# A change to a kernel

A Trainium2 kernel in raw Bass. Each change is traced through the code before it is run; then its result is given, and at the end why.

## The inputs

From the reference program:

~~~python
D_MODEL = 1024
BATCH = 1
SEQ = 512
DEPTH = 2
GRID_W = 64
CTX_LEN = 256
HEAD_DIM = 64
A_HEADS = 8
A_KV_HEADS = 2
B_HEADS = 8
WIN_R = 8
WIN_C = 16
C_HEADS = 4
C_DK = 128
C_DV = 128
CONV_K = 5
CHUNK = 64
Q_BLOCK = 128
D_FF = 4 * D_MODEL
N_BRANCH = 3
ROPE_BASE = 10000.0
EPS = 1e-6
A_Q = A_HEADS * HEAD_DIM
A_KV = A_KV_HEADS * HEAD_DIM
B_W = B_HEADS * HEAD_DIM
C_K = C_HEADS * C_DK
C_V = C_HEADS * C_DV
BRANCH_W = A_Q
IN_SPLITS = (A_Q, A_KV, A_KV, B_W, B_W, B_W, 2 * C_K + C_V, C_V, 2 * C_HEADS, 2 * C_HEADS, N_BRANCH * D_MODEL)
IN_OFFSETS = [int(o) for o in np.cumsum(IN_SPLITS)[:-1]]
N_IN = sum(IN_SPLITS)
F32 = jnp.float32
kernel_name = 'hybrid_dit_gqa_natten_gdelta'
_drawn_inputs = setup_inputs
def setup_inputs(seed: int = 0) -> dict:
    key = jax.random.key(seed)
    ks = jax.random.split(key, 24)
    def nrm(k, shape, scale):
        return scale * jax.random.normal(k, shape, F32)
    def gain(k, shape):
        return 1.0 + 0.02 * jax.random.normal(k, shape, F32)
    dt = jnp.exp(jax.random.uniform(ks[10], (DEPTH, 2, C_HEADS), F32, math.log(1e-3), math.log(1e-1)))
    return {
        'x': nrm(ks[0], (BATCH, SEQ, D_MODEL), 1.0),
        'c': nrm(ks[1], (BATCH, D_MODEL), 1.0),
        'ctx': nrm(ks[2], (BATCH, CTX_LEN, D_MODEL), 1.0),
        'c_ctx': nrm(ks[3], (D_MODEL,), 1.0),
        'w_mod': nrm(ks[4], (DEPTH, D_MODEL, 6 * D_MODEL), 0.5 * D_MODEL ** -0.5),
        'b_mod': nrm(ks[5], (DEPTH, 6 * D_MODEL), 0.01),
        'norm_mix': gain(ks[6], (DEPTH, D_MODEL)),
        'w_in': nrm(ks[7], (DEPTH, D_MODEL, N_IN), D_MODEL ** -0.5),
        'q_norm_a': gain(ks[8], (DEPTH, HEAD_DIM)),
        'k_norm_a': gain(ks[9], (DEPTH, HEAD_DIM)),
        'rpb_b': nrm(ks[11], (DEPTH, B_HEADS, 2 * WIN_R - 1, 2 * WIN_C - 1), 0.1),
        'conv_c': nrm(ks[12], (DEPTH, CONV_K, 2 * C_K + C_V), CONV_K ** -0.5),
        'a_log_c': jnp.log(jax.random.uniform(ks[13], (DEPTH, 2, C_HEADS), F32, 1.0, 16.0)),
        'dt_bias_c': dt + jnp.log(-jnp.expm1(-dt)),
        'o_norm_c': gain(ks[14], (DEPTH, C_DV)),
        'w_branch': nrm(ks[15], (DEPTH, N_BRANCH, BRANCH_W, D_MODEL), BRANCH_W ** -0.5),
        'w_out': nrm(ks[16], (DEPTH, D_MODEL, D_MODEL), D_MODEL ** -0.5),
        'norm_ffn': gain(ks[17], (DEPTH, D_MODEL)),
        'w_ffn1': nrm(ks[18], (DEPTH, D_MODEL, D_FF), D_MODEL ** -0.5),
        'w_ffn2': nrm(ks[19], (DEPTH, D_FF, D_MODEL), D_FF ** -0.5),
        'norm_final': gain(ks[20], (D_MODEL,)),
    }
def setup_inputs(seed=0):
    import zlib
    import numpy as np
    out = dict(_drawn_inputs(seed))
    spreads = {}
    factors = {'b_mod': 2.698,
     'norm_mix': 8.0,
     'q_norm_a': 8.0,
     'k_norm_a': 8.0,
     'rpb_b': 23.861,
     'o_norm_c': 8.0,
     'norm_ffn': 4.414,
     'norm_final': 8.768}
    for name, (base, spread) in spreads.items():
        noise = np.random.default_rng([zlib.crc32(name.encode()), seed]).standard_normal(out[name].shape)
        drawn = base * np.exp(spread * noise) if base else spread * noise
        out[name] = jnp.asarray(drawn.astype(out[name].dtype))
    for name, factor in factors.items():
        out[name] = (out[name] * factor).astype(out[name].dtype)
    return out
~~~

## The kernel

This version passes the check below. Parts that the changes do not touch are left out, as marked.

~~~python
from contextlib import ExitStack
import numpy as np
import concourse.bass as bass
from concourse import mybir
F32 = mybir.dt.float32
F32R = mybir.dt.float32r
ALU = mybir.AluOpType
ACT = mybir.ActivationFunctionType
AX = mybir.AxisListType
P = 128
D = 1024
KC = D // P
LAT, CTX = 512, 256
TOK = LAT + CTX
TT, LT = TOK // P, LAT // P
# ... lines 16 to 53 left out
    pair = (i % HD) // 2
# ... lines 55 to 70 left out
    def mark(self, *key, by=1):
        self.n += by
        self.book[(self.name,) + key] = self.n
        return self.sem, by
    def at(self, *key):
        if self.book["final"]:
            return self.sem, self.book[(self.name,) + key]
        return self.sem, 1
def program(nc, a, out, x_store, skew, bias_rows, z_store, book):
    book["final"] = book.get("final", False)
    with ExitStack() as ctx:
# ... lines 82 to 98 left out
        eps = sb("eps", [P, 2])
# ... lines 100 to 127 left out
        qT, kT = r(0, 4, TOK), r(3072, 4, TOK)
# ... lines 129 to 136 left out
        craw = r(U0, 2, TOK + 8)
        cacc = r(U0 + 2048, 2, TOK + 8)
        csq, crr = r(U0 + 4096, 2, TOK), r(U0 + 6144, 2, TOK)
# ... lines 140 to 169 left out
        tiles = ([4, 5, 0, 1, 2, 3], [5, 4, 3, 2, 1, 0])
# ... lines 171 to 173 left out
        later_mods = [(0, cb) for cb in range(4, 12)] + [(1, cb) for cb in range(12)]
        mod_steps = {(4 * n // 3 // 5, 4 * n // 3 % 5): m for n, m in enumerate(later_mods)}
# ... lines 176 to 181 stand in the diff
            return v.unsqueeze(1).to_broadcast([P, C_H, HALF])
        def along(v, n=P):
# ... lines 184 to 196 left out
        act_done, dve_done, pool_done, pe_done = sig("act_done"), sig("dve_done"), sig("pool_done"), sig("pe_done")
# ... lines 198 to 213 left out
        def pair(*key):
            return PS[book.get(("ps",) + key, 0) % 4]
        def free(*key, by=2):
            return ps_free[book.get(("ps",) + key, 0) % 4], by
# ... lines 218 to 301 left out
        def weights(pe, l, name, i=0):
            pe.wait_ge(*pool_done.at("wlo", l, name, i))
            s = where[l, name, i][2] % NSPL
            return slot_view(wh, s, l, name, i), slot_view(wl, s, l, name, i)
# ... lines 306 to 308 left out
        def _(pe):
            turn["n"] = 0
            mm, tr = nc.tensor.matmul, nc.tensor.transpose
            def project(key, w, ntok, rhs=None, kn=KC, m0=0, ready=None, ps=None, done=True):
                (ah, al), (rh, rl) = w, rhs or (hh, hl)
                ps = take(pe, *key)
                for t0, t1 in ((0, LAT), (LAT, TOK))[:1 if ntok == LAT else 2]:
                    for k in range(kn):
                        if ready and t0 == 0:
                            pe.wait_ge(*ready(k))
                        ahk, alk = ah[:, k, m0:m0 + P], al[:, k, m0:m0 + P]
                        mm(ps[:, t0:t1], ahk, rh[:, k, t0:t1], start=(k == 0), stop=False)
                        mm(ps[:, t0:t1], ahk, rl[:, k, t0:t1], start=False, stop=False)
                        last = mm(ps[:, t0:t1], alk, rh[:, k, t0:t1], start=False, stop=(k == kn - 1))
                last.then_inc(*filled(*key))
# ... lines 324 to 435 left out
            def delta_decays(l, s, d):
                pe.wait_ge(*pool_done.at("R", l, s, d))
# ... lines 438 to 452 left out
            def delta_keys(l, s):
                key_products(take(pe, "G", l, s), kT, l, s).then_inc(*filled("G", l, s))
            def delta_queries(l, s):
                key_products(take(pe, "Q", l, s), qT, l, s).then_inc(*filled("Q", l, s))
# ... lines 457 to 462 left out
            def norm(l, which, ntok):
                ps = take(pe, "ss", l, which)
                for k in range(KC):
                    pe.wait_ge(*act_done.at("sq", l, which, k))
                    for t0, t1 in ((0, LAT), (LAT, TOK))[:1 if ntok == LAT else 2]:
                        last = mm(ps[:, t0:t1], ones, sq_n[:, k % 2, t0:t1], start=(k == 0), stop=(k == KC - 1))
# ... lines 469 to 472 left out
            for l in range(DEPTH):
# ... lines 474 to 492 left out
                else:
                    norm(l, "mix", TOK)
# ... lines 495 to 501 stand in the diff
                        gate_project(l, p - 12)
                    if p == 1:
                        project(("baT", l), weights(pe, l, "ba"), TOK)
                        slot_read(l, "ba", 0, "baT", l)
                    if p == 2:
                        pe.wait_ge(*read("baT", l))
                        ps = take(pe, "ba", l)
# ... lines 509 to 515 stand in the diff
                            b = 32 * t
                            mm(ps[:, b:b + 4], cst[:, C_UI:C_UI + P], gt[:, t, 0:4], start=True, stop=True)
                            mm(ps[:, b + 4:b + 8], cst[:, C_LI:C_LI + P], gt[:, t, 4:8], start=True, stop=True)
# ... lines 519 to 523 left out
                        last.then_inc(*filled("gc", l))
                    if p >= 3 and c_order[p - 3] < 8:
# ... lines 526 to 532 stand in the diff
                        turn_values(("ktok", l, p - 5), kT[:, p - 5, :], dve_done.at("l2", l, p - 1), ktok)
                    if 6 <= p < 10:
                        turn_values(("vtok", l, p - 6), vT4[:, p - 6, :], act_done.at("silu", l, p + 2), vtok)
                gate_project(l, 3)
                pe.wait_ge(*read("ktok", l, 3))
# ... lines 538 to 544 stand in the diff
                    for i in range(5):
                        for d in range(2):
# ... lines 547 to 566 left out
                    for d in range(2):
                        pe.wait_ge(*pool_done.at("kbe", l, s, d))
# ... lines 569 to 579 left out
                    for c in range(2):
# ... lines 581 to 586 left out
                        for d in range(2):
                            pe.wait_ge(*pool_done.at("vb", l, s, d))
# ... lines 589 to 601 left out
                        out_wanted = want_out(l, tiles[0][s])
                        o = [so[d][rows[d], 512:1024] for d in range(2)]
                        if out_wanted:
                            for d in range(2):
                                pe.wait_ge(*pool_done.at("qd", l, s, d))
                            for h in range(C_H):
# ... lines 608 to 615 stand in the diff
                        for h in range(C_H):
                            for d in range(2):
# ... lines 618 to 623 left out
                        if out_wanted:
                            for d in range(2):
                                pe.wait_ge(*pool_done.at("AQ", l, s, d))
# ... lines 627 to 632 left out
                for m in range(4):
                    project(("qk", l, m), weights(pe, l, "qa", m), TOK if l == 0 else LAT)
# ... lines 635 to 642 left out
                for m in range(2):
                    project(("qk", l, 4 + m), weights(pe, l, "ka", m), TOK)
                    slot_read(l, "ka", m, "qk", l, 4 + m)
                project(("vaT", l), weights(pe, l, "va"), TOK)
                slot_read(l, "va", 0, "vaT", l)
                turn_values(("va", l), vraw[:, 0, :], read("vaT", l), va)
                for j in range(6):
# ... lines 650 to 652 left out
                    for t0, t1 in ((0, LAT), (LAT, TOK))[:1 if n == LAT else 2]:
                        last = mm(ps[:, t0:t1], blk, asq[:, t0:t1], start=True, stop=True)
# ... lines 655 to 703 left out
        def attention_scalar(eng, l):
            work = att_pairs(l)
            for p in range(len(work) + 2):
                if p < len(work):
                    br, hp, t = work[p]
                    n = key_tiles(br, t) * P
                    for u in range(2):
# ... lines 711 to 716 left out
                        nc.scalar.activation(prob[br][p % 2][:, u, 0:n], score_ps(l, p)[u][:, 0:n], ACT.Exp,
                                             bias=stat[:, sl, 0:1], accum_out=stat[:, sl, 1:2])\
# ... lines 719 to 738 left out
        def _(sp):
# ... lines 740 to 743 left out
            for n, (l, name, i, kn, pieces, _) in enumerate(slots):
# ... lines 745 to 753 left out
                if n >= NRAW:
                    before = slots[n - NRAW][:3]
                    if slots[n - NRAW][5]:
                        sp.wait_ge(*pool_done.at("wlo", *before))
# ... lines 758 to 773 left out
        def _(act):
            A = nc.scalar.activation
            def norm(l, which, ntok):
                for k in range(KC):
# ... lines 778 to 784 left out
                    A(sq_n[:, k % 2, 0:ntok], xT[:, k, 0:ntok], ACT.Square).then_inc(*act_done.mark("sq", l, which, k))
                act.wait_ge(*full("ss", l, which))
                act.wait_ge(*dve_done.at("eps"))
# ... lines 788 to 793 left out
                for k in range(KC):
                    if which == "fin":
                        act.wait_ge(*pool_done.at("hx", l, which, k))
                        A(fin_T[:, k, 0:ntok], ht[:, k % 3, 0:ntok], ACT.Copy, scale=pcols[:, 0, k:k + 1])\
                            .then_inc(*act_done.mark("fin", k))
                    else:
                        act.wait_ge(*dve_done.at("aff", l, which, k))
                        A(hh[:, k, 0:ntok], ht[:, k % 3, 0:ntok], ACT.Copy).then_inc(*act_done.mark("hhi", l, which, k))
            sent = [0]
            def high(l, name, i=0, ahead=2, cap=None):
                last = where[l, name, i][2] + ahead
                last = min(last, len(order) - 1 if cap is None else where[cap][2])
                while sent[0] <= last:
# ... lines 807 to 812 left out
                    A(slot_view(wh, n % NSPL, *slot), w, ACT.Copy).then_inc(*act_done.mark("whi", *slot))
# ... lines 814 to 818 left out
            A(ccol[:, :, 0:2].rearrange("p k c -> p c k"), craw_c[:, :, :], ACT.Silu).then_inc(*act_done.mark("ccol"))
            for l in range(DEPTH):
                nt = TOK if l == 0 else LAT
                if l == 0:
                    for t in range(TT):
                        act.wait_ge(*full("x", t))
                        A(xT[:, :, t * P:t * P + P], pair("x", t)[:, :].rearrange("p (k n) -> p k n", k=KC), ACT.Copy)\
# ... lines 826 to 839 left out
                def silu_gate(l, m):
                    high(l, "z", m, cap=(l, "z", 3))
                    act.wait_ge(*full("z", l, m))
                    A(z_early[:, m, 0:nt], pair("z", l, m)[:, 0:nt], ACT.Silu).then_inc(*free("z", l, m))
                act.wait_ge(*dve_done.at("craw0", l))
                for p in range(15):
                    if p < 12:
                        j = c_order[p]
                        high(l, "c", j, cap=(l, "z", 3))
                        act.wait_ge(*full("c", l, j))
# ... lines 850 to 863 stand in the diff
                    if p == 2:
                        decays(l)
                    if 2 <= p < 14 and c_order[p - 2] < 8:
                        j = c_order[p - 2]
# ... lines 868 to 880 stand in the diff
                silu_gate(l, 3)
                for m in range(4):
# ... lines 883 to 886 left out
                A(gex[:, :, 2:4, :].rearrange("p t a b -> p t (a b)"), gcs[:, :, 16:32], ACT.Exp)\
                    .then_inc(*act_done.mark("gex2", l))
                act.wait_ge(*dve_done.at("gdiff", l))
                A(gex[:, :, 1, :], gtmp[:, :, :], ACT.Exp).then_inc(*act_done.mark("gex1", l))
                def delta_decays(l, s, d):
# ... lines 892 to 894 left out
                    A(flat(wbuf[d]), flat(wbuf[d]), ACT.Exp, scale=-1.0).then_inc(*act_done.mark("W", l, s, d))
# ... lines 896 to 898 left out
                def delta_queries(l, s):
                    if s == 0:
                        act.wait_ge(*z_saved.at(l))
                    act.wait_ge(*full("Q", l, s))
                    for d in range(2):
                        if s:
                            act.wait_ge(*full("so", l, 2 * s - 1, d))
                        A(flat(aqbuf[d]), pair("Q", l, s)[:, 512 * d:512 * d + 256], ACT.Copy)\
                            .then_inc(*free("Q", l, s, by=1))
                def delta_turned(l, s):
                    act.wait_ge(*full("AT", l, s))
                    for d in range(2):
                        A(flat(tbuf[d]), pair("AT", l, s)[:, 512 * d:512 * d + 256], ACT.Copy)\
                            .then_inc(*free("AT", l, s, by=1))
# ... lines 913 to 919 stand in the diff
                            act.wait_ge(*full("pw", l, s, d, i))
                            if i == 0:
                                act.wait_ge(*dve_done.at("A", l, s, d))
                            A(flat(power(d, i)[2]), pair("pw", l, s, d, i)[:, 0:256], ACT.Copy)\
                                .then_inc(*free("pw", l, s, d, i, by=1 if i < 4 else 2))
                    for d in range(2):
                        act.wait_ge(*full("kcd", l, s, d))
                        A(cdbuf[d].rearrange("p c h n -> p c (h n)"),
                          pair("kcd", l, s, d)[:, :].rearrange("p (c n) -> p c n", c=2)[:, :, 0:256], ACT.Copy, scale=-1.0)\
# ... lines 929 to 932 left out
                    for c in range(2):
                        for d in range(2):
                            n, lo = 2 * s + c, 64 * (c if d == 0 else 1 - c)
                            act.wait_ge(*full("vn", l, n))
                            A(flat(vnbuf[d])[lo:lo + 64, :], pair("vn", l, n)[lo:lo + 64, 512 * d:512 * d + 512], ACT.Copy)\
                                .then_inc(*free("vn", l, n, by=1))
                            if s == TT - 1 and 2 * c + d < 3:
# ... lines 940 to 946 stand in the diff
                    act.wait_ge(*full("qk", l, j))
                    A(qk[:, j, 0:n], pair("qk", l, j)[:, 0:n], ACT.Copy).then_inc(*free("qk", l, j))
                    if j == 1:
                        act.wait_ge(*dve_done.at("oss", l))
                        A(small[:, 0:24], small[:, 0:24], ACT.Sqrt, scale=1.0 / P, bias=eps[:, 0:1])\
# ... lines 952 to 954 left out
                A(vraw[:, 0, :], pair("vaT", l)[:, 0:TOK], ACT.Copy).then_inc(*free("vaT", l))
                act.wait_ge(*full("va", l))
                A(flat(va), pair("va", l)[:, 0:TOK], ACT.Copy).then_inc(*free("va", l))
                act.wait_ge(*read("va", l))
                for j in range(6):
# ... lines 960 to 962 left out
                    A(asq[:, 0:n], qk[:, j, 0:n], ACT.Square).then_inc(*act_done.mark("asq", l, j))
                    act.wait_ge(*full("ass", l, j))
                    A(arr[:, 0:n], pair("ass", l, j)[:, 0:n], ACT.Sqrt, scale=1.0 if j < 4 else 1.0 / HD,
                      bias=eps[:, 1:2] if j < 4 else eps[:, 0:1])\
                        .then_inc(*free("ass", l, j))
                    for x in (2 * j, 2 * j + 1):
# ... lines 969 to 971 left out
                        if x < 8:
                            act.wait_ge(*full(name, l, m))
                            dst, sc = (qB, kB)[x // 4][:, m, :], (SCALE, 1.0)[x // 4]
                            A(windowed(dst[:, 0:LAT]),
                              pair(name, l, m)[:, 0:LAT].rearrange("p (r g c) -> p r g c", r=8, g=8), ACT.Copy, scale=sc)\
                                .then_inc(*free(name, l, m, by=2 if n == LAT else 1))
                            if n == TOK:
                                A(dst[:, LAT:TOK], pair(name, l, m)[:, LAT:TOK], ACT.Copy, scale=sc)\
                                    .then_inc(*free(name, l, m, by=1))
                        else:
# ... lines 982 to 984 left out
                            A(windowed(vraw[:, m % 2, 0:LAT]),
                              pair("vbT", l, m)[:, 0:LAT].rearrange("p (r g c) -> p r g c", r=8, g=8), ACT.Copy)\
                                .then_inc(*free("vbT", l, m, by=1))
                            A(vraw[:, m % 2, LAT:TOK], pair("vbT", l, m)[:, LAT:TOK], ACT.Copy)\
                                .then_inc(*free("vbT", l, m, by=1))
                attention_scalar(act, l)
                def branch_high(l, n, k):
                    A(ohi[n][:, k, 0:nt], (oA, oB, oC)[n][:, k, 0:nt], ACT.Copy).then_inc(*act_done.mark("ohi", l, n, k))
# ... lines 993 to 1003 left out
                for k in range(KC):
                    act.wait_ge(*dve_done.at("merge", l, 23))
                    A(hh[:, k, 0:nt], mT[:, k, 0:nt], ACT.Copy).then_inc(*act_done.mark("mhi", l, k))
# ... lines 1007 to 1009 left out
                for j in range(FF // P):
# ... lines 1011 to 1019 left out
                    A(fh[:, j // GF % 2, j % GF, 0:nt], f, ACT.Copy).then_inc(*act_done.mark("fhi", l, j))
# ... lines 1021 to 1026 left out
            for t in range(LT):
                act.wait_ge(*full("fin", t))
                A(r(16384 + 1024 * t, 1024), pair("fin", t)[:, :], ACT.Copy).then_inc(*free("fin", t))
        @block.vector
        def _(dve):
            V = nc.vector
            def inverse_root(l, which, ntok):
                dve.wait_ge(*read("ss", l, which))
                V.reciprocal(rs_n[:, 0:ntok], rs_n[:, 0:ntok]).then_inc(*dve_done.mark("rs", l, which))
            def norm(l, which, ntok):
# ... lines 1037 to 1041 left out
                for k in range(KC + 1):
                    if k < KC:
                        dve.wait_ge(*pool_done.at("hx", l, which, k))
# ... lines 1045 to 1055 left out
            def attention(l):
                work = att_pairs(l)
                for p in range(len(work) + 2):
                    if p < len(work):
# ... lines 1060 to 1062 left out
                        for u in range(2):
                            ps, sl = score_ps(l, p)[u], 2 * (p % 4) + u
                            if br == "B" and t < LT:
                                h = 2 * hp + u
                                dve.wait_ge(*pool_done.at("E", l, h))
                                V.tensor_tensor(ps[:, 0:256], ps[:, 0:256], ebias[:, h % 4, (1, 0, 0, 2)[t], :], ALU.add)\
                                    .then_inc(*dve_done.mark("bias", l, p, u))
                                dve.wait_ge(*dve_done.at("bias", l, p, u))
                            V.tensor_reduce(stat[:, sl, 0:1], ps[:, 0:n], AX.X, ALU.max, negate=True)\
                                .then_inc(*dve_done.mark("max", l, p, u))
                    if 1 <= p <= len(work):
                        sums = stat[:, 2 * ((p - 1) % 4):2 * ((p - 1) % 4) + 2, 1:2]
                        dve.wait_ge(*act_done.at("exp", l, p - 1, 1))
                        V.reciprocal(sums, sums).then_inc(*dve_done.mark("rsum", l, p - 1))
                    if p >= 2:
# ... lines 1078 to 1084 left out
                        V.tensor_tensor(o, ps, inv, ALU.mult).then_inc(*dve_done.mark("o", l, p - 2))
# ... lines 1086 to 1110 left out
            def norm_gain(l, w):
                dve.wait_ge(*read("modT", l, 6 * w + 3))
                V.scalar_tensor_tensor(out=gains[:, l, w, :, :], in0=modcs[:, l, 24 * w + 8:24 * w + 16, :], scalar=1.0,
                                       in1=along(pcols[:, l, R_MIX + 8 * w:R_MIX + 8 * w + 8], 2),
                                       op0=ALU.add, op1=ALU.mult).then_inc(*dve_done.mark("gain", l, w))
            V.memset(eps[:, 0:1], EPS)
            V.memset(eps[:, 1:2], HD * EPS).then_inc(*dve_done.mark("eps"))
            V.memset(ccol[:, :, :], 0.0).then_inc(*dve_done.mark("ccol0"))
            for l in range(DEPTH):
                nt = TOK if l == 0 else LAT
                pcol, modc = pcols[:, l, :], modcs[:, l, :, :]
                if l == 0:
# ... lines 1123 to 1129 left out
                        modulation(0, cb)
                        modulation_columns(0, cb)
# ... lines 1132 to 1138 stand in the diff
                    V.tensor_tensor(gt[:, :, :], pair("ba", l)[:, 0:96].rearrange("p (t n) -> p t n", t=TT)[:, :, 8:16],
                                    abc[:, 1, :].unsqueeze(1).to_broadcast([P, TT, 8]), ALU.add)\
                        .then_inc(*free("ba", l, by=1))
                    dve.wait_ge(*read("ba", l))
                    V.scalar_tensor_tensor(out=gtmp[:, :, :], in0=gt[:, :, :], scalar=-1.0, in1=gt[:, :, :],
                                           op0=ALU.mult, op1=ALU.max).then_inc(*dve_done.mark("absa", l))
# ... lines 1145 to 1151 left out
                    V.scalar_tensor_tensor(out=gt[:, :, :], in0=gt[:, :, :], scalar=-1.0,
                                           in1=abc[:, 0, :].unsqueeze(1).to_broadcast([P, TT, 8]),
                                           op0=ALU.mult, op1=ALU.mult).then_inc(*dve_done.mark("g", l))
                    V.tensor_scalar(nbeta[:, :, :], bg[:, :, 0:8], -1.0, None, ALU.mult)\
# ... lines 1156 to 1158 left out
                V.memset(craw[:, :, :], 0.0).then_inc(*dve_done.mark("craw0", l))
                for p in range(15):
                    if p < 12:
                        j = c_order[p]
# ... lines 1163 to 1168 stand in the diff
                                ins = V.tensor_scalar(cacc[:, j % 2, 0:W], craw[:, j % 2, 0:W], tap, None, ALU.mult)
                            else:
                                dve.wait_ge(*dve_done.at("tap", l, j, q - 1))
                                ins = V.scalar_tensor_tensor(out=cacc[:, j % 2, 0:W], in0=craw[:, j % 2, q:q + W],
                                                             scalar=tap, in1=cacc[:, j % 2, 0:W], op0=ALU.mult, op1=ALU.add)
# ... lines 1174 to 1191 stand in the diff
                            dve.wait_ge(*full(name, l, m))
                            V.tensor_copy(dst[:, :, m * P:m * P + P],
# ... lines 1194 to 1199 left out
                V.tensor_tensor(gex[:, :, 0, :], gex[:, :, 0, :], bg[:, :, 0:8], ALU.mult)\
                    .then_inc(*dve_done.mark("gb", l))
                dve.wait_ge(*z_saved.at(l))
                V.memset(state[:, 0, :, :], 0.0).then_inc(*dve_done.mark("S0", l))
                seen = set()
# ... lines 1205 to 1211 stand in the diff
                def delta_keys(l, s, d):
                    dve.wait_ge(*act_done.at("W", l, s, d))
                    dve.wait_ge(*full("G", l, s))
                    V.tensor_tensor(flat(pbuf[d]), pair("G", l, s)[:, 512 * d:512 * d + 256], flat(wbuf[d]), ALU.mult)\
                        .then_inc(*free("G", l, s, by=1))
                    dve.wait_ge(*(read if d else read_first)("G", l, s))
                    dve.wait_ge(*pool_done.at("MB", l, s, d))
                    V.tensor_tensor(pbuf[d], pbuf[d], p2buf[d], ALU.mult).then_inc(*dve_done.mark("A", l, s, d))
# ... lines 1220 to 1227 left out
                for d in range(2):
                    delta_keys(l, 0, d)
                for s in range(TT):
# ... lines 1231 to 1251 left out
                    for c in range(2):
# ... lines 1253 to 1257 left out
                        for d in range(2):
                            dve.wait_ge(*(pe_done.at("S", l, n, d, 0) if out_wanted else full("so", l, n, d)))
                            dve.wait_ge(*pool_done.at("Sdec", l, n, d))
# ... lines 1261 to 1281 left out
                dve.wait_ge(*pool_done.at("osq", l))
# ... lines 1283 to 1285 left out
                V.reciprocal(small[:, 32:32 + 4 * to], small[:, 0:4 * to]).then_inc(*dve_done.mark("orr", l))
                dve.wait_ge(*dve_done.at("orr", l))
                ov = Otok[:, 0:to, :].rearrange("p t (h n) -> p (t h) n", h=C_H)
                V.tensor_tensor(ov, ov, along(small[:, 32:32 + 4 * to]), ALU.mult).then_inc(*dve_done.mark("onrm", l))
                for t in range(to):
# ... lines 1291 to 1293 left out
                    V.scalar_tensor_tensor(out=oC[:, :, t * P:t * P + P],
                                           in0=pair("oT", l, t)[:, 0:512].rearrange("p (h n) -> p h n", h=C_H),
                                           scalar=pcol[:, R_ONORM:R_ONORM + 1], in1=siluz[:, :, t * P:t * P + P],
                                           op0=ALU.mult, op1=ALU.mult).then_inc(*free("oT", l, t))
                for j in range(6):
                    n = TOK if j >= 4 else nt
                    dve.wait_ge(*read("ass", l, j))
                    V.reciprocal(arr[:, 0:n], arr[:, 0:n]).then_inc(*dve_done.mark("arr", l, j))
                    dve.wait_ge(*dve_done.at("arr", l, j))
                    g = pcol[:, (R_QN if j < 4 else R_KN):(R_QN if j < 4 else R_KN) + 1]
                    V.scalar_tensor_tensor(out=qk[:, j, 0:n], in0=qk[:, j, 0:n], scalar=g, in1=arr[:, 0:n],
                                           op0=ALU.mult, op1=ALU.mult).then_inc(*dve_done.mark("qkn", l, j))
# ... lines 1306 to 1308 left out
                    dve.wait_ge(*pool_done.at("cos", l, j))
# ... lines 1310 to 1328 left out
                for x in range(24):
# ... lines 1330 to 1333 left out
                    V.tensor_tensor(g if n else acc, pair("br", l, x)[:, 0:nt], g, ALU.mult).then_inc(*free("br", l, x))
# ... lines 1335 to 1345 left out
                def residual(key, j, gate):
                    dve.wait_ge(*full(*key))
                    sp_ = spans(nt)
                    for t0, t1, c in sp_:
                        V.scalar_tensor_tensor(out=xT[:, j, t0:t1], in0=pair(*key)[:, t0:t1],
                                               scalar=modc[:, gate + j, c:c + 1], in1=xT[:, j, t0:t1],
                                               op0=ALU.mult, op1=ALU.add).then_inc(*free(*key, by=2 // len(sp_)))
# ... lines 1353 to 1356 left out
                for g in range(NG + 1):
                    if g < NG:
                        for j in range(GF * g, GF * g + GF):
                            f = ftmp[:, j % 2, 0:nt]
                            dve.wait_ge(*read("ff1", l, j))
                            V.tensor_tensor(f, f, f, ALU.mult).then_inc(*dve_done.mark("fsq", l, j))
# ... lines 1363 to 1374 left out
        def _(pool):
# ... lines 1376 to 1401 left out
            def split(l, name, i=0):
# ... lines 1403 to 1405 left out
                G.tensor_tensor(slot_view(wl, n % NSPL, l, name, i), w,
                                slot_view(wh, n % NSPL, l, name, i).bitcast(F32), ALU.subtract)\
                    .then_inc(*pool_done.mark("wlo", l, name, i))
            def normed(l, which, ntok, ks=range(KC)):
                pool.wait_ge(*dve_done.at("rs", l, which))
                for k in ks:
                    if k >= 3:
                        pool.wait_ge(*(act_done.at("fin", k - 3) if which == "fin" else dve_done.at("h", l, which, k - 3)))
                    G.tensor_tensor(ht[:, k % 3, 0:ntok], xT[:, k, 0:ntok], rs_n[:, 0:ntok], ALU.mult)\
                        .then_inc(*pool_done.mark("hx", l, which, k))
            for l in range(DEPTH):
                load_params(l)
            for l in range(DEPTH):
# ... lines 1419 to 1431 left out
                pool.wait_ge(*pool_done.at("hx", l, "mix", KC - 1))
# ... lines 1433 to 1449 left out
                def delta_masks(l, s, d):
                    t = tiles[d][s]
# ... lines 1452 to 1457 left out
                    G.tensor_tensor(rbuf[d], over_heads(masks[m_cum[d]]), along(gt[:, t, 4 * d:4 * d + 4], HALF), ALU.mult)\
                        .then_inc(*pool_done.mark("R", l, s, d))
                def delta_betas(l, s, d):
                    t = tiles[d][s]
                    if s:
                        pool.wait_ge(*full("X", l, s - 1, d, 4))
                    G.tensor_tensor(p2buf[d], over_heads(masks[m_strict[d]]), along(nbeta[:, t, 4 * d:4 * d + 4], HALF),
                                    ALU.mult).then_inc(*pool_done.mark("MB", l, s, d))
                def delta_queries(l, s, d):
                    t = tiles[d][s]
                    pool.wait_ge(*read("bc", l, s, d))
                    G.tensor_tensor(qdbuf[s % 2][d], qT[:, :, t * P:t * P + P].rearrange("p h (c n) -> p c h n", c=2),
                                    qdbuf[s % 2][d], ALU.mult).then_inc(*pool_done.mark("qd", l, s, d))
                    pool.wait_ge(*read("Q", l, s))
                    pool.wait_ge(*act_done.at("W", l, s, d))
                    G.tensor_tensor(aqbuf[d], aqbuf[d], wbuf[d], ALU.mult).then_inc(*pool_done.mark("QW", l, s, d))
                    pool.wait_ge(*pool_done.at("QW", l, s, d))
                    G.tensor_tensor(aqbuf[d], aqbuf[d], over_heads(masks[m_aq[d]]), ALU.mult)\
                        .then_inc(*pool_done.mark("AQ", l, s, d))
                def delta_keys(l, s, d):
                    t = tiles[d][s]
                    if s == 0:
                        pool.wait_ge(*read("vtok", l, 3))
                        pool.wait_ge(*read("ktok", l, 3))
                        pool.wait_ge(*dve_done.at("gb", l))
                        pool.wait_ge(*z_saved.at(l))
                    if s:
                        pool.wait_ge(*full("so", l, 2 * s - 1, d))
                    G.tensor_tensor(kbuf[d], ktok[:, t, :].rearrange("p (h n) -> p h n", h=C_H),
                                    along(gex[:, t, 0, 4 * d:4 * d + 4]), ALU.mult)\
                        .then_inc(*pool_done.mark("kbe", l, s, d))
                    G.tensor_tensor(vbbuf[d], vtok[:, t, :].rearrange("p (h n) -> p h n", h=C_H),
                                    along(bg[:, t, 4 * d:4 * d + 4]), ALU.mult).then_inc(*pool_done.mark("vb", l, s, d))
                def state_decay(l, s, c):
                    for d in range(2):
                        t, cc, n = tiles[d][s], (c if d == 0 else 1 - c), 2 * s + c
                        if n:
                            pool.wait_ge(*full("so", l, n - 1, d))
                        pool.wait_ge(*(read_first("so", l, n - 1, d) if n else dve_done.at("S0", l)))
                        G.tensor_tensor(state[:, (n + 1) % 2, 4 * d:4 * d + 4, :], state[:, n % 2, 4 * d:4 * d + 4, :],
                                        along(gex[:, t, 2 + cc, 4 * d:4 * d + 4]), ALU.mult)\
                            .then_inc(*pool_done.mark("Sdec", l, n, d))
                for d in range(2):
                    delta_masks(l, 0, d)
# ... lines 1502 to 1509 stand in the diff
                        for d in range(2):
                            delta_masks(l, s + 1, d)
                    state_decay(l, s, 0)
                    for d in range(2):
                        t = tiles[d][s]
                        pool.wait_ge(*full("kcd", l, s, d))
                        pool.wait_ge(*act_done.at("gex1", l))
                        G.tensor_tensor(kbuf[d], ktok[:, t, :].rearrange("p (h n) -> p h n", h=C_H),
                                        along(gex[:, t, 1, 4 * d:4 * d + 4]), ALU.mult)\
                            .then_inc(*pool_done.mark("kd", l, s, d))
# ... lines 1520 to 1534 left out
                G.tensor_tensor(osq[:, 0:to, :], Otok[:, 0:to, :], Otok[:, 0:to, :], ALU.mult)\
                    .then_inc(*pool_done.mark("osq", l))
# ... lines 1537 to 1542 left out
                for j in range(6):
# ... lines 1544 to 1546 left out
                    G.tensor_tensor(rtmp[:, 1, :], qk[:, j, 0:LAT], cst[:, C_COS:C_COS + LAT], ALU.mult)\
                        .then_inc(*pool_done.mark("cos", l, j))
# ... lines 1549 to 1555 left out
                def bias_load(h):
                    if h >= 2:
                        pool.wait_ge(*pool_done.at("E", l, h - 2))
# ... lines 1559 to 1561 left out
                def bias(h):
                    pool.wait_ge(*e_in[h % 2].at(l, h))
                    if h >= 4:
                        pool.wait_ge(*dve_done.at("bias", l, na + per * (h // 2 - 2) + LT - 1, h % 2))
# ... lines 1566 to 1571 left out
                    ins.then_inc(*pool_done.mark("E", l, h))
                pool.wait_ge(*skewed.at("rows"))
                for p in range(len(work)):
                    br, hp, t = work[p]
                    if p == na - 1:
# ... lines 1577 to 1579 left out
                        G.memset(eraw[:, :, :, :], 0.0).then_inc(*pool_done.mark("eraw0", l))
                        pool.wait_ge(*pool_done.at("eraw0", l))
# ... lines 1582 to 1630 left out
~~~

## The check

Each version is built for the chip and then run in the instruction-level simulator with its race detector on. The run must end, and the outputs must be finite and agree with the reference within bounds. A version can fail by a data race, a semaphore race, a deadlock, NaN or inf, wrong values, a read of memory that it has not written, or a refusal by the build. The simulator fills memory that was never written with NaN and refuses most reads of bytes that still belong to an earlier tile.

## Change 1, to the kernel above

~~~diff
--- before.py
+++ after.py
@@ -176,6 +176,8 @@
         m_cum, m_strict, m_aq = ("UI", "LI"), ("LS", "US"), ("UI", "LI")
         def want_out(l, t):
             return l == 0 or t < LT
+        def conv_cols(l, j):
+            return TOK if l == 0 or j >= 4 else LAT
         def flat(v):
             return v.rearrange("p a b -> p (a b)")
         def over_heads(v):
@@ -495,7 +497,7 @@
                 for p in range(15):
                     if p < 12:
                         j = c_order[p]
-                        project(("c", l, j), weights(pe, l, "c", j), TOK,
+                        project(("c", l, j), weights(pe, l, "c", j), conv_cols(l, j),
                                 ready=(lambda k: dve_done.at("h", l, "mix", k)) if p == 0 else None)
                         slot_read(l, "c", j, "c", l, j)
                     else:
@@ -509,7 +511,7 @@
                         for t in range(TT):
                             last = tr(ps[:, 16 * t:16 * t + 16], baT[0:16, t * P:t * P + P], ident[0:16, 0:16])
                         last.then_inc(*filled("ba", l))
-                    if p == 4:
+                    if p == 6:
                         pe.wait_ge(*dve_done.at("g", l))
                         ps = take(pe, "gc", l)
                         for t in range(TT):
@@ -526,7 +528,7 @@
                         j = c_order[p - 3]
                         pe.wait_ge(*act_done.at("csq", l, j))
                         ps = take(pe, "css", l, j)
-                        for t0, t1 in ((0, LAT), (LAT, TOK)):
+                        for t0, t1 in ((0, LAT), (LAT, TOK))[:1 if conv_cols(l, j) == LAT else 2]:
                             last = mm(ps[:, t0:t1], ones, csq[:, j % 2, t0:t1], start=True, stop=True)
                         last.then_inc(*filled("css", l, j))
                     if 5 <= p < 9:
@@ -538,7 +540,8 @@
                 for d in range(2):
                     delta_decays(l, 0, d)
                 delta_keys(l, 0)
-                delta_queries(l, 0)
+                if want_out(l, tiles[0][0]):
+                    delta_queries(l, 0)
                 delta_turned(l, 0)
                 for s in range(TT):
                     turned = None
@@ -608,8 +611,10 @@
                                 for d in range(2):
                                     mm(o[d][:, h * P:h * P + P], qdbuf[s % 2][d][:, chunk[d], h, :], S[:, 4 * d + h, :],
                                        start=(h == 0), stop=False)
-                        if s + 1 < TT:
-                            (delta_keys, delta_queries)[c](l, s + 1)
+                        if c == 0 and s + 1 < TT:
+                            delta_keys(l, s + 1)
+                        if c == 1 and s + 1 < TT and want_out(l, tiles[0][s + 1]):
+                            delta_queries(l, s + 1)
                         pe.wait_ge(*read("vn", l, n))
                         for d in range(2):
                             pe.wait_ge(*pool_done.at("kd", l, s, d))
@@ -850,14 +855,21 @@
                         if p >= 2:
                             act.wait_ge(*dve_done.at("conv", l, c_order[p - 2]))
                         ps = pair("c", l, j)
-                        A(craw[:, j % 2, 2:2 + LAT], ps[:, 0:LAT], ACT.Copy).then_inc(*free("c", l, j, by=1))
-                        A(craw[:, j % 2, LAT + 6:TOK + 6], ps[:, LAT:TOK], ACT.Copy).then_inc(*free("c", l, j, by=1))
+                        if conv_cols(l, j) == LAT:
+                            A(craw[:, j % 2, 2:2 + LAT], ps[:, 0:LAT], ACT.Copy).then_inc(*free("c", l, j))
+                        else:
+                            A(craw[:, j % 2, 2:2 + LAT], ps[:, 0:LAT], ACT.Copy).then_inc(*free("c", l, j, by=1))
+                            A(craw[:, j % 2, LAT + 6:TOK + 6], ps[:, LAT:TOK], ACT.Copy).then_inc(*free("c", l, j, by=1))
                     if 1 <= p < 13:
                         j = c_order[p - 1]
                         act.wait_ge(*dve_done.at("conv", l, j))
                         o = (qT, kT, vT4)[j // 4][:, j % 4, :]
-                        A(o[:, 0:LAT], cacc[:, j % 2, 0:LAT], ACT.Silu).then_inc(*act_done.mark("silu0", l, j))
-                        A(o[:, LAT:TOK], cacc[:, j % 2, LAT + 4:TOK + 4], ACT.Silu).then_inc(*act_done.mark("silu", l, j))
+                        if conv_cols(l, j) == LAT:
+                            A(o[:, 0:LAT], cacc[:, j % 2, 0:LAT], ACT.Silu).then_inc(*act_done.mark("silu", l, j))
+                        else:
+                            A(o[:, 0:LAT], cacc[:, j % 2, 0:LAT], ACT.Silu).then_inc(*act_done.mark("silu0", l, j))
+                            A(o[:, LAT:TOK], cacc[:, j % 2, LAT + 4:TOK + 4], ACT.Silu)\
+                                .then_inc(*act_done.mark("silu", l, j))
                     if p == 1:
                         act.wait_ge(*full("baT", l))
                         A(baT[0:16, :], pair("baT", l)[0:16, 0:TOK], ACT.Copy).then_inc(*free("baT", l))
@@ -868,13 +880,16 @@
                         act.wait_ge(*act_done.at("silu", l, j))
                         if j not in (0, 1, 4, 5):
                             act.wait_ge(*full("css", l, j - 2))
-                        A(csq[:, j % 2, :], (qT, kT)[j // 4][:, j % 4, :], ACT.Square).then_inc(*act_done.mark("csq", l, j))
+                        n = conv_cols(l, j)
+                        A(csq[:, j % 2, 0:n], (qT, kT)[j // 4][:, j % 4, 0:n], ACT.Square)\
+                            .then_inc(*act_done.mark("csq", l, j))
                     if p >= 3 and c_order[p - 3] < 8:
                         j = c_order[p - 3]
                         act.wait_ge(*full("css", l, j))
                         if j not in (4, 5):
                             act.wait_ge(*dve_done.at("l2", l, c_order[c_order.index(j) - 2] if j > 5 or j in (2, 3) else 6 + j))
-                        A(crr[:, j % 2, :], pair("css", l, j)[:, 0:TOK], ACT.Sqrt, bias=eps[:, 0:1])\
+                        n = conv_cols(l, j)
+                        A(crr[:, j % 2, 0:n], pair("css", l, j)[:, 0:n], ACT.Sqrt, bias=eps[:, 0:1])\
                             .then_inc(*free("css", l, j))
                     if p >= 12:
                         silu_gate(l, p - 12)
@@ -913,7 +928,8 @@
                 for d in range(2):
                     delta_decays(l, 0, d)
                 delta_turned(l, 0)
-                delta_queries(l, 0)
+                if want_out(l, tiles[0][0]):
+                    delta_queries(l, 0)
                 for s in range(TT):
                     for i in range(5):
                         for d in range(2):
@@ -940,7 +956,8 @@
                                 high(l, "qa", 2 * c + d, ahead=0)
                     if s + 1 < TT:
                         delta_turned(l, s + 1)
-                        delta_queries(l, s + 1)
+                        if want_out(l, tiles[0][s + 1]):
+                            delta_queries(l, s + 1)
                 for j in range(6):
                     n = TOK if j >= 4 else nt
                     high(l, *(("qa", j) if j < 4 else ("ka", j - 4)))
@@ -1132,7 +1149,6 @@
                     params(1)
                     norm_gain(0, 0)
                 norm(l, "mix", TOK)
-                W = TOK + 4
                 def decays(l):
                     dve.wait_ge(*read_first("ba", l))
                     dve.wait_ge(*abc_in.at(l))
@@ -1163,6 +1179,7 @@
                         dve.wait_ge(*read("c", l, j))
                         if p >= 2:
                             dve.wait_ge(*act_done.at("silu", l, c_order[p - 2]))
+                        W = conv_cols(l, j) if conv_cols(l, j) == LAT else TOK + 4
                         for q in range(CONV):
                             tap = pcol[:, R_CONV + 12 * q + j:R_CONV + 12 * q + j + 1]
                             if q == 0:
@@ -1174,18 +1191,19 @@
                             ins.then_inc(*dve_done.mark(*(("tap", l, j, q) if q < CONV - 1 else ("conv", l, j))))
                     if p == 2:
                         decays(l)
-                    if p == 5:
+                    if p == 7:
                         dve.wait_ge(*full("gc", l))
                         V.tensor_copy(gcs[:, :, :], pair("gc", l)[:, 0:32 * TT].rearrange("p (t n) -> p t n", t=TT))\
                             .then_inc(*free("gc", l))
                     if p >= 3 and c_order[p - 3] < 8:
                         j = c_order[p - 3]
-                        x = (qT, kT)[j // 4][:, j % 4, :]
+                        n = conv_cols(l, j)
+                        x = (qT, kT)[j // 4][:, j % 4, 0:n]
                         dve.wait_ge(*read("css", l, j))
-                        V.reciprocal(crr[:, j % 2, :], crr[:, j % 2, :]).then_inc(*dve_done.mark("crr", l, j))
+                        V.reciprocal(crr[:, j % 2, 0:n], crr[:, j % 2, 0:n]).then_inc(*dve_done.mark("crr", l, j))
                         dve.wait_ge(*dve_done.at("crr", l, j))
                         V.scalar_tensor_tensor(out=x, in0=x, scalar=float(P) ** -0.5 if j < 4 else 1.0,
-                                               in1=crr[:, j % 2, :], op0=ALU.mult, op1=ALU.mult)\
+                                               in1=crr[:, j % 2, 0:n], op0=ALU.mult, op1=ALU.mult)\
                             .then_inc(*dve_done.mark("l2", l, j))
                     for name, dst, m in (("ktok", ktok, p - 5), ("vtok", vtok, p - 6)):
                         if 0 <= m < 4:
@@ -1205,7 +1223,8 @@
                 def delta_decays(l, s, d):
                     dve.wait_ge(*full("bc", l, s, d))
                     if s:
-                        dve.wait_ge(*pool_done.at("QW", l, s - 1, d))
+                        last_read = "QW" if want_out(l, tiles[0][s - 1]) else None
+                        dve.wait_ge(*(pool_done.at("QW", l, s - 1, d) if last_read else dve_done.at("A", l, s - 1, d)))
                     V.tensor_tensor(wbuf[d], pair("bc", l, s, d)[:, 256:512].rearrange("p (h n) -> p h n", h=C_H),
                                     along(gcs[:, tiles[d][s], 4 * d:4 * d + 4], HALF), ALU.subtract)\
                         .then_inc(*free("bc", l, s, d, by=1))
@@ -1502,8 +1521,9 @@
                 for d in range(2):
                     delta_betas(l, 0, d)
                 for s in range(TT):
-                    for d in range(2):
-                        delta_queries(l, s, d)
+                    if want_out(l, tiles[0][s]):
+                        for d in range(2):
+                            delta_queries(l, s, d)
                     for d in range(2):
                         delta_keys(l, s, d)
                     if s + 1 < TT:
~~~

### Trace

1. The hunks, in order.
- `conv_cols(l, j)` is new: 768 columns when l is 0 or j >= 4, else 512.
- PE conv projection: its column count, into pair ("c", l, j).
- PE "gc" product: moves from p == 4 to p == 6. It takes a PSUM pair, and waits for dve "g".
- PE "css": column count.
- PE `delta_queries`: gated by `want_out`, both at s = 0 and inside the chunk loop.
- ACT craw copies, silu, csq and crr: width, `free` amounts, and mark "silu0" dropped for the narrow case.
- ACT `delta_queries`: gated in two places.
- DVE: `W` becomes per j; the gcs copy moves from p == 5 to p == 7; crr, l2 and x get width n; `delta_decays` may wait on "A" in place of "QW".
- Pool `delta_queries`: gated.

2. Narrow conv, l = 1, j = 0. PE writes columns 0:512 of the pair. ACT copies to `craw[:, 0, 2:514]` and releases with the default by=2, the same total as the old 1 + 1. DVE uses W = 512, so tap q = 4 reads columns 4:516. Columns 514 and 515 lie in the gap before LAT + 6 = 518. That gap is zeroed by `V.memset(craw[:, :, :], 0.0)` and written by neither copy. Silu reads `cacc[:, 0, 0:512]`. The edge value is right and every byte read has a writer.

3. Narrow csq, css and crr. Square writes 0:512, css reads only `(0, LAT)`, and Sqrt reads `pair(...)[:, 0:512]` and writes crr 0:512. Reciprocal and the l2 multiply use the same n. One release is worth 2, as before. Is a 512:768 part of qT read afterwards at l = 1? Q products are skipped when `want_out` is false, and `tiles[0]` = [4, 5, 0, ...], `tiles[1]` = [5, 4, 3, ...]: at s = 0, 1 both directions hold tiles 4 and 5, later both hold 0 to 3. So the gates agree for both directions, and the stale columns are left alone by the printed readers.

4. Gated Q. PE takes "Q" for s + 1 only if wanted, ACT copies under the same test, and Pool under the same test again. For l = 1 the first is s = 2, taken by PE in s = 1, c = 1. ACT's `z_saved` wait under `if s == 0` vanishes for l = 1. The printed Pool `delta_keys` and the DVE "S0" path have their own `z_saved` waits; whether ACT's buffers need it depends on memory placement in omitted lines.

5. `delta_decays` on DVE at l = 1, s = 1 or 2. wbuf was last read by "A"'s first multiply when no QW exists. The new wait `dve_done.at("A", l, s - 1, d)` follows that read on the same engine. It closes.

6. The order of conv blocks is needed for the gc move. `c_order` is left out, but printed lines pin it down. The turn at p waits for `l2` of j = p - 1, so ktok 0 at p = 5 needs j = 4. Vtok 0 at p = 6 needs silu of j = 8. The crr wait takes the block two places earlier for j > 5 and for j = 2, 3, and `6 + j` for j = 0, 1. This fits 4, 5, 6, 7, 8, 9, 10, 11, 0, 1, 2, 3. Hence `c_order[3]` = 7, so a css is issued at p = 6, and `c_order[7]` = 11.

7. PSUM pairs: `PS[book.get(...) % 4]`, four pairs in rotation by take order. Before the change, with gc at take n in p = 4: css 5 is n + 1, c 9 is n + 2, css 6 is n + 3, ktok 0 is n + 4. The fourth later take needs gc released. DVE at p = 5 waits for c 9 (n + 2, free to proceed) and then copies gc. The rotation moves on.

8. After the change, PE at p = 6 runs: project c 10, then gc at n, css 7 at n + 1, ktok 1 at n + 2 (5 <= 6 < 9), vtok 0 at n + 3 (6 <= 6 < 10). At p = 7 the first act is `project(("c", l, j), ...)` with j = 11, whose `take` is n + 4. That is gc's pair, so PE must see `free("gc", l)` before it writes there.

9. Who gives `free("gc", l)`? Only the DVE copy, now under `if p == 7`. In the DVE loop the `if p < 12` block stands ahead of it, and at p = 7 it begins with `dve.wait_ge(*read("c", l, j))` for j = 11. That read completes when ACT's two craw copies release pair ("c", l, 11), and ACT first waits `full("c", l, 11)`, the end of PE's projection. The chain is: PE's c 11 waits for gc's release; that release stands behind DVE's wait for c 11; DVE's wait needs ACT; ACT needs PE's c 11. A closed cycle.

10. Could another take sit elsewhere and break it? Does a turn use one pair? DVE waits `full(name, l, m)` for each m and reads that key's pair, so yes, one per call. Gate projections begin at p = 12. The `mod_steps` keys are pairs with second part below 5, fitting the s, i loop of the delta stage, not this one. Could the `take` not wait? There are only four pairs of 1024 fp32 columns, all eight banks (the Trainium skill's PSUM page gives 8 banks of 2 KiB), so gc's data must be read before reuse, and `free` exists for that wait. The engine streams run in program order, so DVE cannot reach the gc copy early.

11. Does it occur on the first pass? The p loop is not gated by layer, and at l = 0 the take counts are the same, so it is met in layer 0. Earlier steps reach it: PE at p = 6 needs "g" (done at DVE p = 2), css 7 needs csq 7, and ktok 1 needs l2 of j = 5 from DVE p = 4. None needs c 11.

12. Weighing: the narrowing and gating of layer 1 are consistent in the printed lines. The moved gc pair is held across a fourth later take whose result its own reader awaits first. This is certain on every schedule and precedes anything in layer 1. The expected result is a hang in layer 0, at the projection of conv block 11.

Verdict before the run: it deadlocks (chance of passing: 6 in 100).

### Result

The version deadlocked.

~~~text
DeadlockException: Deadlock detected!
simulate(): machine quiescent with 41 timeline(s) still parked — deadlock:
  core 0 I-21425: parked on SemWait { wait: SyncWait { sync_type: semaphore, id: 143, ant_name: Some("pool_done"), wait_mode: sem_ge_imm, wait_value: Some(20), wait_reg: None }, receive_overhead_ns: 0 }
  core 0 I-22352: parked on SemWait { wait: SyncWait { sync_type: semaphore, id: 102, ant_name: Some("ps_full2"), wait_mode: sem_ge_imm, wait_value: Some(9), wait_reg: None }, receive_overhead_ns: 4 }
  core 0 I-26073: parked on SemWait { wait: SyncWait { sync_type: semaphore, id: 106, ant_name: Some("ps_free2"), wait_mode: sem_ge_imm, wait_value: Some(18), wait_reg: None }, receive_overhead_ns: 11 }
  core 0 I-29854: parked on SemWait { wait: SyncWait { sync_type: semaphore, id: 141, ant_name: Some("act_done"), wait_mode: sem_ge_imm, wait_value: Some(50), wait_reg: None }, receive_overhead_ns: 35 }
  core 0 I-801: parked on SemWait { wait: SyncWait { sync_type: semaphore, id: 106, ant_name: Some("ps_free2"), wait_mode: sem_ge_imm, wait_value: Some(16), wait_reg: None }, receive_overhead_ns: 29 }
[cut]
~~~

## Trying a fix

Step 9 names the cycle. `ps_free2` >= 16 fits PE's take for c 11, `ps_full2` >= 9 ACT's wait for it, and `ps_free2` >= 18 DVE's read wait before `if p == 7`. The gc release must precede that wait; `p == 6` keeps the PE move.

~~~diff
--- before.py
+++ after.py
@@ -1192,5 +1192,5 @@
                     if p == 2:
                         decays(l)
-                    if p == 7:
+                    if p == 6:
                         dve.wait_ge(*full("gc", l))
                         V.tensor_copy(gcs[:, :, :], pair("gc", l)[:, 0:32 * TT].rearrange("p (t n) -> p t n", t=TT))\
~~~

At p == 6 DVE waits only for c 10, which PE projects before gc, so the copy can release gc's pair before c 11 takes it. The css 7, ktok 1 and vtok 0 takes reuse pairs released without gc. No count changes. The risk left is in layer 1, which the hang hid: the narrowed widths and the skipped Q products, whose lost waits seem covered by the waits for "A" and "so". Chance of passing: 87 in 100.

The patched version failed with a data race.

~~~text
RaceCondition: Single-core race (core 0)
READ(gex) without proper synchronization with prior op WRITE(gex) which is Activation instruction #899, but this READ is only synchronized with Activation instructions through #898.
Prior Instruction I-24348 : ACT Activation out=[dt.float32@gex_set+16:[[192, 128], [32, 6], [1, 16]]] in=[dt.float32@gcs_set+16:[[192, 128], [32, 6], [1, 16]], 0, 1, 0] func=ActivationFunctionType.Exp  update:S[act_done]++1
Current Instruction I-30788 :  PL TensorTensor wait:S[dve_done]>=676 out=[dt.float32@R_set+26624:[[27648, 128], [1, 512]]] in=[dt.float32@R_set+25600:[[27648, 128], [1, 512]], dt.float32@gex_set+144:[[192, 128], [1, 4], [0, 128]]] op=AluOpType.mult  update:S[pool_done]++1
~~~

### A second try, on top of the first

The run shows that the first fault is gone: the hang has given way to a race that it hid. Pool's read at gex+144 is 32 * 4 + 16, tile 4, third group, d = 0: `state_decay` at s = 0, c = 0, whose `dve_done` wait fits "S0". The unordered write #899 starts at gex+16, ACT's "gex2" Exp. Pool's wait for "gb" likely reaches only #898, and `state_decay` names no "gex2". Formerly Pool's `read("Q", l, 0)` came first, released by ACT after "gex2". The gate `if want_out(l, tiles[0][s])` removes it for l = 1, s = 0. `state_decay`, the only printed reader of that part, must wait itself. "kbe" and "kd" keep "gb" and "gex1"; ACT's dropped `z_saved` wait is covered through "A", which follows DVE's.

~~~diff
--- before.py
+++ after.py
@@ -1509,4 +1509,5 @@
                                     along(bg[:, t, 4 * d:4 * d + 4]), ALU.mult).then_inc(*pool_done.mark("vb", l, s, d))
                 def state_decay(l, s, c):
+                    pool.wait_ge(*act_done.at("gex2", l))
                     for d in range(2):
                         t, cc, n = tiles[d][s], (c if d == 0 else 1 - c), 2 * s + c
~~~

The wait orders every decay of a layer after that layer's "gex2" write. ACT makes that mark before its first `delta_decays`, from gcs alone, so nothing it needs stands behind a state decay and no cycle forms. No increment or count changes. The risk left is another wait in layer 1 that only the skipped Q work supplied to a left-out line; the printed readers each have one of their own. Chance of passing: 80 in 100.

The patched version passed the check.

The run confirms both repairs together; it was not run on a chip. The patch cures: `state_decay` waits on "gex2", the repeats adding no order, and the DVE copy gives up one pass of its delay. "At p == 6 DVE waits only for c 10" is false: `act_done.at("silu", l, c_order[p - 2])` and "tap" stand there too. "Seem covered" missed "gex2". The narrowing was never run alone. The tries guess at left-out lines for "gb" and `take`.

## Why change 1 failed

The rule for the hang comes from the kernel's own code: four PSUM pairs rotate by `PS[book.get(("ps",) + key, 0) % 4]`, and a pair's next `take` needs its reader's `free`, so the reader must not wait for the fourth later take, or for one after it, before it releases. The kernel before the change was protected by copying at p == 5 a gc issued at p == 4, whose pair was first wanted again by "ktok" 0, after the p = 5 projection.

The runs showed a second fault. Its rule is that a read of what another engine wrote needs a wait for that write, directly or through a chain, and a gate that removes work removes the waits that the work carried. Before the change Pool's `delta_queries` ran ahead of every `state_decay`, and its waits on "bc", "Q" and "W" carried the order after "gex2".

A chip would hang too: the Trainium skill's page on debugging hangs lists an unsatisfiable set of semaphore waits as a cause.

The trace in hindsight. The forecast was right, and by the real cause. Steps 8 and 9 decided it. The recount agrees, and the run bears out step 10's reading that `take` waits. Steps 6 and 10 rested on left-out lines, `c_order` and `take`.

Step 12 claims too much in "the narrowing and gating of layer 1 are consistent in the printed lines". The first try's run raced at Pool's read of `gex[:, t, 2 + cc, ...]`, at l = 1, s = 0. Its printed order after "gex2" ran through the waits on `read("bc", l, s, d)`, `read("Q", l, s)` and "W" in Pool's `delta_queries`, which the gate removes. Step 4 followed only ACT's dropped `z_saved` wait and missed this.

To carry over. When a product or its copy moves in a loop over rotating PSUM pairs, count the takes between fill and release; if the fourth later take, or one after it, feeds a wait that its reader meets before releasing the pair, the engines lock. When a gate skips work, list the waits that the work carried and find which later reads leaned on them.
